# A change to a kernel

A Trainium2 kernel in Tile. Each change is traced through the code before it is run; then its result is given, and at the end why.

## The inputs

From the reference program:

~~~python
D_MODEL = 1024
BATCH = 1
SEQ = 512
DEPTH = 2
GRID_W = 64
CTX_LEN = 256
HEAD_DIM = 64
A_HEADS = 8
A_KV_HEADS = 2
A_WINDOW = 128
A_BLOCK = 128
B_HEADS = 8
NA_ROWS = 8
NA_COLS = 16
QA_W = A_HEADS * HEAD_DIM
KVA_W = A_KV_HEADS * HEAD_DIM
QKVB_W = B_HEADS * HEAD_DIM
EVEN_SPLITS = (QA_W, QA_W + KVA_W, QA_W + 2 * KVA_W, QA_W + 2 * KVA_W + QKVB_W, QA_W + 2 * KVA_W + 2 * QKVB_W)
EVEN_IN = QA_W + 2 * KVA_W + 3 * QKVB_W
EVEN_OUT = (A_HEADS + B_HEADS) * HEAD_DIM
C_HEADS = 16
C_Q_RANK = 384
C_KV_RANK = 256
C_NOPE = 64
C_ROPE = 32
C_V = 64
C_IN = C_Q_RANK + C_KV_RANK + C_ROPE
C_OUT = C_HEADS * C_V
Q_BLOCK = 128
D_FF = 4 * D_MODEL
N_EVEN = (DEPTH + 1) // 2
N_ODD = DEPTH // 2
ROPE_THETA = 10000.0
NORM_EPS = 1e-6
NEG_INF = -1e30
kernel_name = 'hybrid_prefix_dit_block'
~~~

The reference program's inputs, by name, type and shape:

~~~text
x: float32 [1, 512, 1024]
c: float32 [1, 1024]
ctx: float32 [1, 256, 1024]
c_ctx: float32 [1024]
ada_w: float32 [2, 1024, 6144]
ada_b: float32 [2, 6144]
norm_mix: float32 [2, 1024]
norm_mlp: float32 [2, 1024]
mlp_w1: float32 [2, 1024, 4096]
mlp_w2: float32 [2, 4096, 1024]
e_w_in: float32 [1, 1024, 2304]
e_w_out: float32 [1, 1024, 1024]
a_q_norm: float32 [1, 64]
a_k_norm: float32 [1, 64]
a_sink: float32 [1, 8]
b_q_norm: float32 [1, 64]
b_k_norm: float32 [1, 64]
b_rpb: float32 [1, 8, 15, 31]
o_w_in: float32 [1, 1024, 672]
o_qa_norm: float32 [1, 384]
o_kva_norm: float32 [1, 256]
o_w_uq: float32 [1, 384, 1536]
o_w_ukv: float32 [1, 256, 2048]
o_qn_nope: float32 [1, 64]
o_qn_rope: float32 [1, 32]
o_kn_nope: float32 [1, 64]
o_kn_rope: float32 [1, 32]
o_w_out: float32 [1, 1024, 1024]
~~~

## The kernel

This version passes the check below. Parts that the changes do not touch are left out, as marked.

~~~python
from collections import defaultdict
from contextlib import ExitStack
import numpy as np
import concourse.bass as bass
import concourse.tile as tile
from concourse import mybir
from concourse._compat import with_exitstack
F32 = mybir.dt.float32
F32R = mybir.dt.float32r
BF16 = mybir.dt.bfloat16
AF = mybir.ActivationFunctionType
ALU = mybir.AluOpType
AX = mybir.AxisListType
NL = 512
NCX = 256
NT = NL + NCX
EPS = 1e-6
RPB_PAD = 24
SEG = ((0, NL), (NL, NCX))
WCOLS = 1024
UNITS0_OF = {"kva": 0, "qa01": 1, "qa23": 2, "kqb0": 3, "kqb1": 4, "kqb2": 5, "kqb3": 6}
class Clock:
    LAG = {("pe", "act"): 0.2, ("pe", "dve"): 0.2, ("act", "pe"): 0.25, ("dve", "pe"): 0.25, ("pool", "pe"): 0.2,
           ("pool", "dve"): 0.08, ("dma", "pe"): 0.0, (None, "pe"): 0.0}
    def __init__(self):
        self.t = defaultdict(float)
        self._done = defaultdict(lambda: (0.0, None))
        self._used = defaultdict(lambda: (0.0, None))
# ... lines 29 to 37 left out
    def at(self, a, table, eng):
# ... lines 39 to 92 left out
class Engine:
    def __init__(self, eng, name, clock):
        self.eng, self.name, self.clock = eng, name, clock
# ... lines 96 to 102 left out
class Ring:
    def __init__(self, clock, pool, tags, shape, dtype=F32):
        self.clock, self.pool, self.shape, self.dtype = clock, pool, shape, dtype
        self.free = [(0.0, t) for t in tags]
        self.held, self.gone = {}, []
# ... lines 108 to 111 left out
    def get(self, name, shape=None, dtype=None):
        slot = min(self.free, key=lambda f: f[0])
        self.free.remove(slot)
        shape = list(shape or self.shape)
        if isinstance(slot[1], str):
            t = self.pool.tile(shape, dtype or self.dtype, tag=slot[1], bufs=1, name=name)
        else:
            t = slot[1][:, 0:int(np.prod(shape[1:]))]
            if len(shape) == 3:
                t = t.rearrange("p (a b) -> p a b", a=shape[1])
        self.clock.set_done(t, slot[0], None)
        self.clock.set_used(t, slot[0], None)
        self.held[t.tensor.name, t.offset] = slot[1]
        return t
    def put(self, t):
        slot = self.held.pop((t.tensor.name, t.offset))
        if not any(slot is g for g in self.gone):
            self.free.append((self.clock.used(t), slot))
    def drop(self, views):
        self.gone += views
        self.free = [f for f in self.free if not any(f[1] is g for g in views)]
    def give(self, other):
        slot = min(self.free, key=lambda f: f[0])
        self.free.remove(slot)
        other.free.append(slot)
class Need:
    def __init__(self, ring, n):
        self.ring, self.n = ring, n
    def ready(self):
        f = self.ring.free
        return sorted(x[0] for x in f)[self.n - 1] if len(f) >= self.n else None
class Slots:
    def __init__(self, tiles):
        self.free = list(tiles)
        self.gone = []
    def drop(self, t):
        self.gone.append(t)
        self.free = [f for f in self.free if f is not t]
    def ready(self):
        return 0.0 if self.free else None
    def get(self):
        return self.free.pop(0)
    def put(self, t):
        if not any(t is g for g in self.gone):
            self.free.append(t)
def begins(clock, wants):
    est = clock.t["pe"] + 0.03
    for d in wants:
# ... lines 160 to 162 left out
        elif hasattr(d, "ready"):
            r = d.ready()
            if r is None:
# ... lines 166 to 170 left out
def weave(clock, streams, always):
# ... lines 172 to 177 left out
    for g in streams:
        w = advance(g)
        if w is not None:
            live.append([g, w])
    while live:
        best = None
        for e in live:
            est = begins(clock, e[1])
            if est is not None and (best is None or est < best[0] - 1e-9):
                best = (est, e)
        assert best is not None, "no stream can go on"
# ... lines 189 to 191 left out
        if w is None:
# ... lines 193 to 195 left out
def chain(*gens):
    for g in gens:
        yield from g
@with_exitstack
def hybrid_block(
    ctx: ExitStack,
    tc: tile.TileContext,
    xT: bass.AP,
# ... lines 204 to 209 stand in the diff
    mlp_w2: bass.AP,
    e_w_in: bass.AP,
    e_w_out: bass.AP,
    gains: bass.AP,
    rows: bass.AP,
    rpb: bass.AP,
    e_w_v: bass.AP,
    o_w_in: bass.AP,
    o_w_qkv: bass.AP,
    o_w_out: bass.AP,
    ident_in: bass.AP,
    perm_in: bass.AP,
    rope_in: bass.AP,
    ropeq_in: bass.AP,
    rope96_in: bass.AP,
    wmask_in: bass.AP,
    nmask_in: bass.AP,
    out: bass.AP,
):
    nc = tc.nc
    ctx.enter_context(tc.manual_schedule())
# ... lines 231 to 233 left out
    sp = Engine(nc.sync, "sp", ck)
    mm = pe.matmul
    nc.scalar.preload_act_table_set("natural_log_exp_and_others")
    cp = ctx.enter_context(tc.tile_pool(name="cp", bufs=1))
    big = ctx.enter_context(tc.tile_pool(name="big", bufs=1))
    wp = ctx.enter_context(tc.tile_pool(name="wp", bufs=1))
    sm = ctx.enter_context(tc.tile_pool(name="sm", bufs=4))
    pp = ctx.enter_context(tc.tile_pool(name="pp", bufs=1, space=bass.MemoryType.PSUM))
    def area(tag):
        return big if tag in ("A", "B", "x") else late
# ... lines 244 to 247 left out
    def lazy(tag, n, shape):
        box = []
        def f():
            if not box:
                box.append(ring(late, tag, n, shape))
            return box[0]
        return f
    sqs, qgs = lazy("sq", 2, [128, NT]), lazy("qg", 5, [128, NT])
# ... lines 256 to 259 left out
    cc_sb = const(cc, "cc_sb", sp)
    x_sb = big.tile([128, 8, NT], F32, tag="x", name="x_in")
    xv, cv = xT.rearrange("(k p) t -> p k t", p=128), ctxT.rearrange("(k p) t -> p k t", p=128)
    for k in range(0, 8, 2):
        sp.dma_start(x_sb[:, k:k + 2, 0:NL], xv[:, k:k + 2])
        sp.dma_start(x_sb[:, k:k + 2, NL:NT], cv[:, k:k + 2])
    ident = const(ident_in, "ident")
    adab_sb = const(ada_b, "adab_sb")
    norms_sb = const(norms, "norms_sb")
    gains_sb = const(gains, "gains_sb")
    rows_sb = const(rows, "rows_sb")
# ... lines 271 to 282 left out
    def prepare_constants():
# ... lines 284 to 289 left out
        dve.tensor_scalar(nsink, sinks[:, :, None].to_broadcast([128, 8, 2]), -1.0, None, op0=ALU.mult)
        dve.tensor_copy(ident_b, ident)
    class Weights:
        def __init__(self, seq):
            self.seq, self.at = seq, 0
            self.raws = ring(wp, "raw", 3, [128, WCOLS])
            self.his = ring(wp, "wh", 3, [128, WCOLS], F32R)
            self.los = ring(wp, "wl", 3, [128, WCOLS], F32R)
            self.loaded, self.split = [], []
            self.spare, self.lent, self.lead = 0, 0, 1.5
        def load(self, most=9):
            while most > 0 and self.at < len(self.seq) and len(self.raws.free) > self.spare - self.lent:
                ap, name = self.seq[self.at]
                self.at += 1
                most -= 1
                n = ap.shape[1] * ap.shape[2] if len(ap.shape) == 3 else ap.shape[1]
                raw = self.raws.get(f"raw_{name}", [128, n])
                sp.dma_start(raw, ap.rearrange("p k m -> p (k m)") if len(ap.shape) == 3 else ap)
                self.loaded.append((raw, n, name))
        def pump(self, force=False, eng=None):
            while self.loaded and self.his.free and (
                    force or max(ck.done(self.loaded[0][0]), self.his.ready()) <= ck.t["pe"] + self.lead):
                raw, n, name = self.loaded.pop(0)
# ... lines 313 to 318 left out
                self.load()
        def take(self, name):
            if not self.split:
                self.load()
                self.pump(True)
            w = self.split.pop(0)
            assert w[2] == name, (w[2], name)
# ... lines 326 to 335 left out
    def copy(dst, src, psum=True):
        e = pick(src.free_size(), psum)
        if e is act:
            act.activation(dst, src, AF.Copy)
        else:
            dve.tensor_copy(dst, src)
# ... lines 342 to 345 left out
    def split(hi, lo, src, eng=None):
        copy(hi, src, False)
        (eng or pick2(src.free_size())).tensor_tensor(lo, src, hi.bitcast(F32), op=ALU.subtract)
    def hi_of(dst, src, g=None):
        e = pick(src.free_size(), True)
        if e is act:
            act.activation(dst, src, AF.Copy, scale=1.0 if g is None else g)
        elif g is None:
# ... lines 354 to 356 left out
    def lo_of(dst, src, hi, g=None):
        if g is None:
# ... lines 359 to 367 left out
        mm(ps, wh, ah, start=first, stop=False)
        mm(ps, wh, al, start=False, stop=False)
        mm(ps, wl, ah, start=False, stop=last)
# ... lines 371 to 373 left out
    def gemm(ps, w, a, kt=8):
# ... lines 375 to 379 left out
        mm(ps, ah, wh, start=first, stop=False)
        mm(ps, ah, wl, start=False, stop=False)
        mm(ps, al, wh, start=False, stop=last)
    UNITS0 = ["kva", "qa01", "vb0", "qa23", "kqb0", "kqb1", "vb1", "kqb2", "vb2", "kqb3", "vb3"]
    seq = []
    for i, u in enumerate(UNITS0):
        if u[0] == "v":
            seq.append((e_w_v[int(u[2])], u))
        else:
            seq += [(e_w_in[UNITS0_OF[u], j], f"{u}_{j}") for j in range(2)]
    seq += [(e_w_out[m], f"eo{m}") for m in range(8)]
    def mlp_seq(layer):
        for c in range(4):
            for f in range(8):
                yield mlp_w1[layer, c * 8 + f], f"w1_{layer}_{c}_{f}"
            for m in range(8):
                yield mlp_w2[layer, c, m], f"w2_{layer}_{c}_{m}"
    seq += list(mlp_seq(0))
    seq += [(o_w_in[t], f"oi{t}") for t in (3, 4, 0, 1, 2)]
    for i in range(4):
        seq += [(o_w_qkv[i, :, 0:896], f"kv{2 * i}")] + ([(o_w_in[5], "oi5")] if i == 0 else [])
        seq += [(o_w_qkv[i, :, 896:1664], f"uq{i}"), (o_w_qkv[i, :, 1664:2176], f"kv{2 * i + 1}")]
    seq += [(o_w_out[m], f"oo{m}") for m in range(8)]
# ... lines 403 to 408 stand in the diff
        e_c = sm.tile([128, 8, 2], F32, tag="ec", bufs=1, name="e_c")
        act.activation(e_c, cc_sb, AF.Exp, scale=-1.0)
        dve.tensor_scalar(e_c, e_c, 1.0, None, op0=ALU.add)
# ... lines 412 to 472 stand in the diff
        for cond in range(2):
            dve.scalar_tensor_tensor(
                a[:, :, cond], sc[:, :, cond], 1.0, norms_sb[:, which, layer, :],
                op0=ALU.add, op1=ALU.mult)
        return a, mod[layer][:, 24 * which:24 * which + 8, :]
    def gate(layer, which):
        return mod[layer][:, 24 * which + 16:24 * which + 24, :]
    def rsq(parts, n, name, box):
        v = sm.tile([128, 32], F32, tag="v", name=f"v_{name}")
        for st, c0, inv in parts:
            dve.tensor_scalar(v[:, c0:c0 + st.free_size()], st, float(inv), EPS, op0=ALU.mult, op1=ALU.add)
# ... lines 484 to 488 left out
        w = sm.tile([128, 32], F32, tag="w", bufs=2, name=f"w_{name}")
        dve.tensor_tensor(w[:, 0:n], y0[:, 0:n], y0[:, 0:n], op=ALU.mult)
        dve.tensor_tensor(w[:, 0:n], w[:, 0:n], v[:, 0:n], op=ALU.mult)
        dve.tensor_scalar(w[:, 0:n], w[:, 0:n], -0.5, 1.5, op0=ALU.mult, op1=ALU.add)
# ... lines 493 to 502 left out
    def spread(r, y, t0, n, p=(0, 128)):
        for t in range(n // 128):
            c = t0 // 128 + t
            mm(r[p[0]:p[1], t * 128:(t + 1) * 128], y[:, c:c + 1].to_broadcast([128, p[1] - p[0]]), ident,
               start=True, stop=True, skip_group_check=True)
    class Fold:
        def __init__(self, mring, xt, T, cf, tags, name):
            self.x, self.T, self.cf, self.name, self.mring = xt, T, cf, name, mring
            self.hh = area(tags[0]).tile([128, 8, T + 2], F32R, tag=tags[0], name=f"hh_{name}")
            self.hl = area(tags[1]).tile([128, 8, T + 2], F32R, tag=tags[1], name=f"hl_{name}")
            b = cf[1]
            copy(self.hh[:, :, NL:NL + 2], b, False)
            dve.tensor_tensor(self.hl[:, :, NL:NL + 2], b, self.hh[:, :, NL:NL + 2].bitcast(F32), op=ALU.subtract)
            self.parts = [(0, 0, NL, 0)] + ([(1, NL, NCX, NL + 2)] if T == NT else [])
        def put(self, k):
            a = self.cf[0]
            for si, t0, n, c0 in self.parts:
                act.activation(self.hh[:, k, c0:c0 + n], self.x[:, k, t0:t0 + n], AF.Copy, scale=a[:, k, si:si + 1])
                dve.scalar_tensor_tensor(self.hl[:, k, c0:c0 + n], self.x[:, k, t0:t0 + n], a[:, k, si:si + 1],
                                         self.hh[:, k, c0:c0 + n].bitcast(F32), op0=ALU.mult, op1=ALU.subtract)
            sq = sqs().get(f"nsq_{self.name}{k}")
            act.activation(sq[:, 0:self.T], self.x[:, k, 0:self.T], AF.Square)
            if k == 0:
                self.acc = sq
            elif k < 7:
                pool.tensor_tensor(self.acc[:, 0:self.T], self.acc[:, 0:self.T], sq[:, 0:self.T], op=ALU.add)
                sqs().put(sq)
            else:
                dve.tensor_tensor(self.acc[:, 0:self.T], self.acc[:, 0:self.T], sq[:, 0:self.T], op=ALU.add)
                sqs().put(sq)
        def stat(self):
            nb = self.T // 128
            st = self.mring.get(f"nst_{self.name}", [128, 16])
# ... lines 536 to 539 left out
            self.mring.put(st)
            self.r = qgs().get(f"fr_{self.name}")
            return box[0]
        def spread(self, y):
            for si, t0, n, _ in self.parts:
                r = self.mring.get(f"nr_{self.name}{si}")
                spread(r, y, t0, n)
                copy(self.r[:, t0:t0 + n], r[:, 0:n])
                self.mring.put(r)
        def free(self):
            qgs().put(self.r)
        def segs(self):
            if self.T == NT:
                return [(NL, NCX + 2, [(1, NL, NCX, 2)], 0), (0, NL, [(0, 0, NL, 0)], None)]
            return [(256, 258, [(0, 256, 256, 0)], 256), (0, 256, [(0, 0, 256, 0)], None)]
        def evac(self, ps, seg, dst, box):
            _, _, parts, sh = seg
            if sh is not None:
# ... lines 558 to 562 left out
    class Half:
        def __init__(self, name, emit, locs, chunks, dst, ready, sdone=None, vdone=None, sink=None):
            self.name, self.emit, self.locs, self.chunks, self.dst, self.ready = name, emit, locs, chunks, dst, ready
            self.sdone, self.vdone, self.sink = sdone or (lambda: None), vdone or (lambda: None), sink
            self.vready = lambda: True
            self.scored = 0
            self.p = [None, None]
    class LazyV:
        def __init__(self, f):
            self.f = f
        def __getitem__(self, h):
            return self.f(h)
    def scores(halves, S, P, sums, h, turn):
        for i, hf in enumerate(halves):
# ... lines 577 to 607 left out
            for b in range(2):
                act.activation(p[:, b, 0:256], c[:, b, :], AF.Exp, bias=nm[:, b:b + 1],
                               accum_out=hf.sums[:, 0, h, b:b + 1])
            S.put(c)
            for s, b, w, _ in loc:
                act.activation(p[:, b, 256:256 + w], s, AF.Exp, bias=nm[:, b:b + 1],
                               accum_out=hf.sums[:, 1, h, b:b + 1])
# ... lines 615 to 623 left out
    def values(halves, M, O, P, PT, RB, sums):
        for hf in halves:
# ... lines 626 to 636 left out
            for ci in range(nch):
# ... lines 638 to 640 left out
                pt = M.get(f"pp_{hf.name}{ci}")
# ... lines 642 to 693 left out
    class Job:
        def __init__(self, name, ready=None):
            self.name, self.ready = name, ready or (lambda: True)
            self.done, self.early, self.prepped = False, False, False
        def prep(self, M):
            yield from ()
    class Wide(Job):
        def __init__(self, name, a, segs, ready=None):
            super().__init__(name, ready)
            self.a, self.segs = a, segs
# ... lines 704 to 758 left out
    def mixer0(hh, hl, ap, oT, proj, first, box):
        S, O, M, A = banks(0, 1, 2), banks(3), banks(6, 4, 5), banks(7)
        P = ring(ap, "P", 3, [128, 2, 648])
        PT = ring(ap, "PT", 3, [128, 512])
# ... lines 763 to 780 left out
        room = oT[:, 6:8, :].rearrange("p k t -> p (k t)")
        lent = [room[:, j * 512:(j + 1) * 512] for j in range(3)]
# ... lines 783 to 785 left out
        class Unit(Job):
            def __init__(self, name, tiles):
                super().__init__(name)
                self.early = True
                self.tiles = tiles
                self.normed = [t for t in tiles if t[0] != "v"]
                self.cw = 128 * len(self.normed)
                self.r, self.out = [], {}
# ... lines 794 to 895 left out
        class V(Wide):
            def __init__(self, i, box):
                super().__init__(f"vb{i}", (hh, hl), SEG)
                self.box = box
# ... lines 900 to 909 left out
            def finish(self, M):
                yield [VF]
                dst = VF.get(self.name)
                for i0 in (0, 4):
                    yield [self.vt, M]
                    pt = M.get(f"vtp_{self.name}{i0}", [128, 4, 128])
# ... lines 916 to 930 left out
        def qk(ps, h, q, qc, kd, kl, k0, n, last=True):
# ... lines 932 to 980 left out
        def na_pair(i):
# ... lines 982 to 984 left out
            class KQ(Unit):
                def gemm(self, M):
# ... lines 987 to 994 left out
                    yield from super().gemm(M)
                def prep(self, M):
                    if i == 0:
                        BT.free.append((ck.used(tab), "z1"))
                    yield [lambda: "toep" in box, BT]
                    box["b"] = BT.get(f"bt{i}")
                    for h in range(2):
                        bt = box["b"][:, h]
                        th = box["toep"][:, h * 480:h * 480 + 256].rearrange("p (r k j) -> p k r j", r=8, k=4)
                        for o0, k0, kn in ((0, 0, 4), (256, 1, 3), (448, 0, 3)):
                            v4 = lambda t: t[:, o0:o0 + kn * 64].rearrange("p (k r j) -> p k r j", k=kn, r=8)
                            pool.tensor_tensor(v4(bt), th[:, k0:k0 + kn], v4(nmask), op=ALU.add)
                    TO.put(box["toep"])
                    yield from super().prep(M)
# ... lines 1009 to 1031 left out
            for f in range(2):
                ns = (2 * f, 2 * f + 1)
                chunks = list(ctxc)
                for c, (c0, kn) in enumerate(((0, 64), (64, 128), (192, 128), (320, 128), (448, 64))):
                    bl = [n for n in ns if key0[n] <= c0 and c0 + kn <= key0[n] + nkey[n]]
                    if bl:
                        chunks.append((kn, vs(c, kn), bl[0] - ns[0], len(bl), [256 + c0 - key0[n] for n in bl]))
# ... lines 1039 to 1047 left out
            def dstc(o, r):
                dve.tensor_tensor(oT[:, 4 + i, NL:NT], o, r, op=ALU.mult)
# ... lines 1050 to 1063 left out
        add2 = PT.get("shift_p")
        copy(add2.rearrange("p (s n) -> p s n", s=2), first[6])
        for i in range(6):
            if i % 2 == 0:
                kva.r.append(RAW.get(f"ur_kva{i // 2}", [128, 2, 128]))
            y, add = box[0][:, i:i + 1], add2[:, (i // 4) * 256:(i // 4 + 1) * 256]
            for dst, c in ((kva.r[-1][:, i % 2, :], slice(0, 128)), (va[:, i, :], slice(128, 256))):
                dve.scalar_tensor_tensor(dst, first[i][:, c], y, add[:, c], op0=ALU.mult, op1=ALU.add)
        PT.put(add2)
        kva.done = True
        def masks():
            yield [lambda: ("kva", 0) in named, wm]
            dve.tensor_copy(wmask_b, wm)
            TO.put(wm)
            named["mask"] = True
        turn, end = [0], []
# ... lines 1080 to 1086 stand in the diff
    def mixer1(fold, proj, M):
        S, O = banks(), banks()
        def hand_over():
            yield [lambda: bool(lateP), M.need(4)]
            for r in (S, S, S, O):
                M.give(r)
        lr = big.tile([128, 2, 3072], F32R, tag="A", name="lr")
        kb = big.tile([128, 8, NT], F32R, tag="B", name="kb")
        zt = late.tile([128, 4096], F32, tag="oT1", name="zt")
# ... lines 1096 to 1099 left out
        tab = late.tile([128, 640], F32, tag="rope", name="ropeq")
# ... lines 1101 to 1105 left out
        sq_, qg_ = sqs(), qgs()
        R = slice(64, 96)
        a3 = (fold.hh, fold.hl)
        class Low(Wide):
            def __init__(self, name, k, nk, z, dst, gcol, rank, segs, sh):
                super().__init__(name, a3, segs)
                self.k, self.nk, self.z, self.dst, self.gcol, self.rank, self.sh = k, nk, z, dst, gcol, rank, sh
# ... lines 1113 to 1115 left out
            def evac(self, ps, seg):
                fold.evac(ps, seg, self.t, self.b)
# ... lines 1118 to 1120 left out
            def finish(self, M):
                T = self.dst[0].shape[2]
                z = self.z[:, self.k]
                qg_.put(self.t)
                yield [sq_]
                sq = sq_.get(f"lsq_{self.name}")
                act.activation(sq[:, 0:T], z, AF.Square)
# ... lines 1128 to 1131 left out
                dve.tensor_tensor(acc[:, 0:T], acc[:, 0:T], sq[:, 0:T], op=ALU.add)
                sq_.put(sq)
# ... lines 1134 to 1137 left out
                stats(st, acc, 0, 1, T // 128)
                sq_.put(acc)
                box = []
                yield from rsq([(st[:, 0:T // 128], 0, 1.0 / self.rank)], T // 128, self.name, box)
                M.put(st)
                for t0, n in SEG[:1 + (T == NT)]:
# ... lines 1144 to 1153 left out
        class Rot(Wide):
            def __init__(self):
                super().__init__("oi5", a3, fold.segs())
# ... lines 1157 to 1159 left out
            def evac(self, ps, seg):
                fold.evac(ps, seg, self.t, self.b)
# ... lines 1162 to 1164 left out
            def gemm(self, M):
                yield from super().gemm(M)
                fold.free()
# ... lines 1168 to 1218 left out
            pc = late.tile([128, 6 * NT + 1536], F32, tag="C", name="P1")
            pd = late.tile([128, 6144], F32R, tag="D", name="D1")
# ... lines 1221 to 1230 left out
            oh = big.tile([128, 12, NL], F32R, tag="A", name="oh1")
            return out_tile(), lambda k: oh[:, k, :], lambda k: oh[:, 8 + k, :] if k < 4 else lateP["ol"][:, k - 4, :]
        class SlotView:
            def __init__(self, key):
                self.key = key
            @property
            def free(self):
# ... lines 1238 to 1240 left out
            def get(self, name=None, shape=None):
                return lateP[self.key].get()
            def put(self, t):
                lateP[self.key].put(t)
        lent = []
        P, PT, Q = (SlotView(k) for k in ("P", "PT", "Q"))
# ... lines 1247 to 1250 left out
        class KV(Job):
            def __init__(self, i, box):
                super().__init__(f"kv{i}", lambda: "oi4" in named)
                self.i, self.box = i, box
# ... lines 1255 to 1281 left out
            def prep(self, M):
                raw = self.raw
# ... lines 1284 to 1295 left out
            def finish(self, M):
                raw = self.raw
# ... lines 1298 to 1311 left out
        class UQ(Job):
            def __init__(self, i, boxes):
                super().__init__(f"uq{i}", lambda: "oi2" in named)
                self.i, self.boxes = i, boxes
                self.raw = []
# ... lines 1317 to 1334 left out
            def prep(self, M):
# ... lines 1336 to 1349 left out
                for b, raw in enumerate(self.raw):
                    yield [sq_, y]
                    x = hd(raw)
# ... lines 1353 to 1355 left out
                    dve.tensor_tensor(xr, xr, r_qr[:, None, :].to_broadcast([128, 8, 32]), op=ALU.mult)
                    tu = sq_.get(f"tu_{self.name}{b}", [128, 2, 8, 32])
                    rotate(xr, qcos[:, 2 * b:2 * b + 2], qsin[:, 8 * b:8 * b + 8], tu[:, 0], tu[:, 1], 8)
                    sq_.put(tu)
            def finish(self, M):
                yield from self.out(0, M)
            def out(self, p, M):
                qs = []
                for h in range(2):
                    yield [Q, M] + self.raw
                    q = Q.get()
                    ps = M.get(f"qt_{self.name}{p}{h}")
                    c0 = (2 * p + h) * 96
                    for b in range(4):
                        pe.transpose(ps[0:96, b * 128:(b + 1) * 128], self.raw[b // 2][:, b % 2, c0:c0 + 96], ident)
# ... lines 1371 to 1375 left out
                if p == 1:
                    for r in self.raw:
                        qg_.put(r)
        class Second(Job):
            def __init__(self, uq):
                super().__init__(uq.name + "b")
                self.uq, self.done, self.prepped = uq, True, True
            def finish(self, M):
                yield from self.uq.out(1, M)
# ... lines 1385 to 1427 left out
                                   vdone))
        for i in range(8):
            pair(i)
        turn, end = [0], []
        W.lead = 2.0
        jobs[0].first(M, fold)
        proj.make = made
# ... lines 1435 to 1441 stand in the diff
    def add_res(xt, m, ps, g, t0, n, si):
        dve.scalar_tensor_tensor(xt[:, m, t0:t0 + n], ps[:, 0:n], g[:, m, si:si + 1], xt[:, m, t0:t0 + n],
                                 op0=ALU.mult, op1=ALU.add)
    class Out:
        def __init__(self, name, make, segs):
            self.name, self.make, self.segs = name, make, segs
            self.have, self.open = 0, []
# ... lines 1449 to 1454 left out
        def tile(self, M, m):
            wt = W.take(f"{self.name}{m}")
            return m, wt, [M.get(f"ps_{self.name}{m}{si}") for si in range(len(self.segs))]
# ... lines 1458 to 1461 left out
        def early(self, M, ms, ready, finished, keep):
            yield [ready]
            self.begin()
            for m in ms:
                yield [lambda: len(M.free) >= len(self.segs) + keep]
# ... lines 1467 to 1472 left out
                    yield [self.hi(k), self.lo(k), self.open[-1][1][1]]
                    self.mm(self.open[-1], k)
            yield [lambda: 7 in finished]
            for k in range(8):
                self.part(k)
            yield [self.hi(7), self.lo(7)]
# ... lines 1479 to 1485 stand in the diff
                else:
                    t = self.tile(M, m)
                    for k in range(8):
                        self.mm(t, k)
                for si, (t0, n) in enumerate(self.segs):
                    add_res(xt, m, t[2][si], g, t0, n, si)
                    M.put(t[2][si])
# ... lines 1493 to 1503 stand in the diff
        for c in range(4):
            uh = area(tags[0]).tile([128, 8, T], F32R, tag=tags[0], name=f"uh{layer}{c}")
            ul = area(tags[1]).tile([128, 8, T], F32R, tag=tags[1], name=f"ul{layer}{c}")
            for f in range(8):
                first = c == 0 and f == 0
                name = f"{layer}_{c}_{f}"
# ... lines 1510 to 1513 left out
                for seg in fold.segs():
                    ps = M.get(f"p1_{name}{seg[0]}")
                    a = cols((fold.hh, fold.hl), seg[0], seg[1])
# ... lines 1517 to 1519 left out
                if first:
                    y = fold.stat()
                    for ps, seg, a in pss:
                        mm3(ps[:, 0:seg[1]], w(7), a(7), False, True)
                    fold.spread(y)
                r = qgs().get(f"r_{name}")
                for ps, seg, _ in pss:
                    fold.evac(ps, seg, r, box)
                    M.put(ps)
                    for si, t0, n, o in seg[2]:
                        act.activation(r[:, t0:t0 + n], r[:, t0:t0 + n], AF.Relu, bias=box[0][:, si:si + 1])
                u = sqs().get(f"u_{name}")
                act.activation(u[:, 0:T], r[:, 0:T], AF.Square)
                qgs().put(r)
# ... lines 1534 to 1539 stand in the diff
                wts = [W.take(f"w2_{layer}_{c}_{m}") for m in ms]
                if c == 3 and ms[0] == 0 and nxt is not None:
                    nf = nxt()
                pss = {m: [M.get(f"p2_{layer}{c}{m}{si}") for si in range(len(segs))] for m in ms}
                for ks in (range(7), (7,)):
                    for m, wt in zip(ms, wts):
                        for ps, (t0, n) in zip(pss[m], segs):
                            for k in ks:
                                mm3(ps[:, 0:n], tile8(wt)(k), cols((uh, ul), t0, n)(k), k == 0, k == 7)
                for m, wt in zip(ms, wts):
                    for si, (t0, n) in enumerate(segs):
                        add_res(xt, m, pss[m][si], g, t0, n, si)
                        M.put(pss[m][si])
                    if c == 3:
                        if nxt is None:
                            sp.dma_start(out[m * 128:(m + 1) * 128, :], xt[:, m, 0:NL])
# ... lines 1556 to 1561 stand in the diff
    first = [t for ring_ in (banks(0, 1, 2, 3, 4, 5),) for t in (ring_.get(f"g_kva{i}", [128, 256]) for i in range(6))]
    with tc.tile_pool(name="az", bufs=1) as az:
        B = banks(6, 7)
        raws = {}
        azr = Ring(ck, az, [f"az{i}" for i in range(16)], [128, 1024])
        azq = Ring(ck, az, [f"aq{i}" for i in range(3)], [128, NT])
        azw = Ring(ck, az, [f"ar{i}" for i in range(2)], [128, 256])
        for e in (1, 0):
            for c in range(4):
# ... lines 1571 to 1583 stand in the diff
        bs = [az.tile([128, 8, 2], F32R, name=f"shift{i}") for i in range(2)]
        rr = az.tile([128, NT], F32, name="rr")
        rows_, held, box, wt = {}, {}, [], []
        w = lambda k: tuple(x[:, (k % 4) * 256:(k % 4 + 1) * 256] for x in wt[k // 4])
        parts_of = lambda t, k: [(t[:, k, t0:t0 + n], si, t0, n) for si, (t0, n) in enumerate(SEG)]
        def warm(n):
            ps = B.get("warm", [128, 128])
# ... lines 1591 to 1593 left out
        def part(e, c, fill=0):
            ps = B.get(f"ada_c{e}{c}", [128, 256])
            for half in range(2):
                if half and fill:
                    warm(fill)
                for g in range(4):
                    mm(ps[32 * g:32 * g + 32, :], sT[:, 4 * half + g, :], raws[e, c, half][:, g, :],
                       start=half == 0, stop=half == 1, skip_group_check=True)
            row = rows_[e, c] = azw.get(f"ada_row{e}{c}")
            act.activation(row, ps, AF.Copy)
            B.put(ps)
        def turn(e, c):
            row = rows_.pop((e, c))
            pt = held[e, c] = B.get(f"ada_pt{e}{c}", [128, 2, 128])
            for j in range(2):
                pe.transpose(pt[:, j, :], row[:, j * 128:(j + 1) * 128], ident)
            azw.put(row)
            m = sm.tile([128, 2, 2], F32, tag="mc", bufs=2, name=f"mc{e}{c}")
            dve.reduce_sum(m, pt.rearrange("p c (g o) -> p c o g", g=4)[:, :, 0:2, :], axis=AX.X)
            B.put(pt)
            k = slice(2 * c, 2 * c + 2)
            i = slice(8 * e + 2 * c, 8 * e + 2 * c + 2)
            dst = mod[0][:, i, :]
            dve.tensor_tensor(dst, m, adab_sb[:, 0, i][:, :, None].to_broadcast([128, 2, 2]), op=ALU.add)
            if e == 1:
                dve.scalar_tensor_tensor(coef[:, k, :], dst, 1.0, norms_sb[:, 0, 0, k][:, :, None].to_broadcast(
                    [128, 2, 2]), op0=ALU.add, op1=ALU.mult)
# ... lines 1621 to 1645 left out
        for k in range(8):
            sq = acc if k == 0 else azq.get(f"nsq_a0{k}")
            act.activation(sq, x_sb[:, k, :], AF.Square)
            if k:
                dve.tensor_tensor(acc, acc, sq, op=ALU.add)
                azq.put(sq)
        lead, W.lead = W.lead, -1e9
# ... lines 1653 to 1680 left out
        act.activation(rr[:, NL:NT], rs[1][:, 0:NCX], AF.Copy)
# ... lines 1682 to 1725 left out
        ps = B.get("shift_w", [2, 256])
# ... lines 1727 to 1734 left out
        first.append(pp.tile([128, 2, 256], F32, tag="b7", bufs=1, name="shift_p"))
        for si in range(2):
            mm(first[6][:, si, :], ident[0:2, si:si + 1].to_broadcast([2, 128]), sw[0:2, :], start=True, stop=True)
        whole(7)
        W.pump(True, dve)
        W.lead = lead
        W.pump(True)
    oT = big.tile([128, 8, NT], F32, tag="x", name="oT")
    ORDER = list(range(8))
    def made0():
        oh = big.tile([128, 8, NT], F32R, tag="A", name="oh0")
        ol = big.tile([128, 8, NT], F32R, tag="B", name="ol0")
        return oT, lambda k: oh[:, k, :], lambda k: ol[:, k, :]
    proj = Out("eo", made0, SEG)
    with tc.tile_pool(name="at0", bufs=1) as ap0:
        M0 = mixer0(hh, hl, ap0, oT, proj, first, box)
    late = ctx.enter_context(tc.tile_pool(name="late", bufs=1))
    x1 = big.tile([128, 8, NT], F32, tag="x", name="x1")
    for k in range(0, 8, 2):
# ... lines 1754 to 1762 stand in the diff
    proj.rest(M1, x1, gate(1, 0), fold)
    mlp(M1, 1, fold, x1, gate(1, 1), ("A", "oT1"), None)
def _constants():
    f = np.float32
    ident = np.eye(128, dtype=f)
    perm = np.zeros((128, 32), f)
    for m in range(32):
        perm[64 + (m ^ 8), m] = 1
    t = np.arange(NL)
    row, col = t // 64, t % 64
    def table(dim):
        half = dim // 4
        inv = (f(10000.0) ** (-np.arange(half, dtype=f) / f(half))).astype(f)
        c, s = np.zeros((dim, NL), f), np.zeros((dim, NL), f)
        for p, pos in enumerate((row, col)):
            ang = pos.astype(f)[None, :] * inv[:, None]
            b = p * 2 * half
            c[b:b + half] = np.cos(ang)
            c[b + half:b + 2 * half] = np.cos(ang)
            s[b:b + half] = -np.sin(ang)
            s[b + half:b + 2 * half] = np.sin(ang)
        return np.stack([c, s], 1)
    def tokens(tab):
        return tab.reshape(tab.shape[0], 2, 4, 128).transpose(3, 1, 2, 0)
    t64, t32 = tokens(table(64)), tokens(table(32))
    rope = np.concatenate([t64[:, 0].reshape(128, 256), np.repeat(t64[:, 1][:, :, None], 4, 2).reshape(128, 1024)], 1)
    ropeq = np.concatenate([t32[:, 0].reshape(128, 128), np.repeat(t32[:, 1][:, :, None], 4, 2).reshape(128, 512)], 1)
    neg = f(-1e30)
    i, j = np.arange(128)[:, None], np.arange(128)[None, :]
    wmask = np.stack([np.where(j >= i, f(0), neg), np.where(j <= i, f(0), neg)], 1).astype(f)
    def nm(cb, k0, kn):
        m = np.zeros((8, 16, kn, 8, 8), f)
        for qi in range(16):
            c = 16 * cb + qi
            c0 = min(max(c - 8, 0), 48)
            for kg in range(kn):
                for kj in range(8):
                    kc = 8 * (k0 + kg) + kj
                    if not c0 <= kc < c0 + 16:
                        m[:, qi, kg, :, kj] = neg
        return m.reshape(128, kn * 64)
    nmask = np.concatenate([nm(1, 1, 4), nm(0, 0, 3), nm(3, 5, 3)], 1)
    return {"ident_in": ident, "perm_in": perm, "rope_in": rope, "ropeq_in": ropeq, "rope96_in": table(32),
            "wmask_in": wmask, "nmask_in": nmask}
def _tiles(w, c=128):
    k, n = w.shape
    return w.reshape(k // 128, 128, n // c, c).transpose(2, 1, 0, 3)
def _layout(i):
    def pad(v):
        return np.concatenate([v, np.zeros(128 - v.shape[0], v.dtype)])
    d = {}
# ... lines 1814 to 1820 stand in the diff
    d["mlp_w2"] = np.stack([np.stack([_tiles(w[c * 1024:(c + 1) * 1024]) for c in range(4)]) for w in i["mlp_w2"]])
    t = _tiles(i["e_w_in"][0])
    units = [(4, 5), (0, 1), (2, 3)] + [(10 + j, 6 + j) for j in range(4)]
    d["e_w_in"] = np.stack([np.concatenate([t[a], t[b]], 2).reshape(128, 2, 4, 256).transpose(1, 0, 2, 3)
                            for a, b in units])
    d["e_w_v"] = t[14:18]
    d["e_w_out"] = _tiles(i["e_w_out"][0])
    two = lambda v: np.concatenate([v, v])
    kr = i["o_kn_rope"][0]
    cols = [two(i["a_q_norm"][0]), two(i["a_k_norm"][0]), two(i["b_q_norm"][0]), two(i["b_k_norm"][0]),
            two(i["o_kn_nope"][0]), pad(np.concatenate([i["o_qn_nope"][0], i["o_qn_rope"][0]])),
            np.concatenate([kr, kr, kr, kr])]
    cols += list(i["o_qa_norm"][0].reshape(3, 128)) + list(i["o_kva_norm"][0].reshape(2, 128))
    d["gains"] = np.stack(cols, 1)
    row = lambda v: np.broadcast_to(v.reshape(1, -1), (128, v.size))
    d["rows"] = np.concatenate([row(i["a_q_norm"]), row(i["a_k_norm"]), row(i["o_qn_rope"]), row(i["a_sink"])], 1)
    d["rpb"] = np.stack([np.pad(np.pad(i["b_rpb"][0], ((0, 0), (0, 0), (0, 1))).reshape(-1), RPB_PAD)[RPB_PAD + 7 - s:][:3840]
                         for s in range(16)])
    w = i["o_w_in"][0]
    d["o_w_in"] = _tiles(np.concatenate([w[:, 0:640], w[:, 576:672], w[:, 576:608]], 1))
    ukv = i["o_w_ukv"][0].reshape(256, 16, 2, 64)
    kv = np.concatenate([_tiles(ukv[:, :, s].reshape(256, 1024)) for s in range(2)], 3).reshape(8, 128, 512)
    uq = _tiles(i["o_w_uq"][0], 384).reshape(4, 128, 1152)
# ... lines 1844 to 1850 stand in the diff
    import concourse.bacc as _bacc
    from concourse.bass_utils import run_bass_kernel_spmd as _run
    laid = _layout({k: np.asarray(v) for k, v in inputs.items()})
    laid.update(_constants())
    nc = _bacc.Bacc("TRN2", target_bir_lowering=False, num_devices=1)
    arrays, args = {}, []
    for name in _INS:
        a = np.ascontiguousarray(laid[name])
# ... lines 1859 to 1864 left out
    return np.ascontiguousarray(r.results[0]["out_0_dram"].T)[None]
~~~

## The check

Each version is built for the chip and then run in the instruction-level simulator with its race detector on. The run must end, and the outputs must be finite and agree with the reference within bounds. A version can fail by a data race, a semaphore race, a deadlock, NaN or inf, wrong values, a read of memory that it has not written, or a refusal by the build. The simulator fills memory that was never written with NaN and refuses most reads of bytes that still belong to an earlier tile. Tile gives a tile its slot at its first write; tiles of one tag take their slots in the order in which the code first writes them, while other ready work may be reordered; a deadlock over slots is found when the kernel is built.

## Change 1, to the kernel above

~~~diff
--- before.py
+++ after.py
@@ -204,6 +204,7 @@
     ctxT: bass.AP,
     cc: bass.AP,
     ada_w: bass.AP,
+    ada_t: bass.AP,
     ada_b: bass.AP,
     norms: bass.AP,
     mlp_w1: bass.AP,
@@ -403,6 +404,7 @@
     seq += list(mlp_seq(1))
     W = Weights(seq)
     sT = cp.tile([128, 8, 32], F32, name="sT")
+    srow = ctx.enter_context(tc.tile_pool(name="dp", bufs=1, space=bass.MemoryType.DRAM)).tile([2, 1024], F32, name="srow")
     mod = [cp.tile([128, 48, 2], F32, name=f"mod{i}") for i in range(2)]
     def silu():
         dve.memset(sT, 0.0)
@@ -412,61 +414,91 @@
         r_c = sm.tile([128, 8, 2], F32, tag="rc", bufs=1, name="r_c")
         dve.reciprocal(r_c, e_c)
         dve.tensor_tensor(sT[:, :, 0:2], cc_sb, r_c, op=ALU.mult)
-    def ada_load(ring_, layer, j, e, k):
-        raw = ring_.get(f"ada_raw{layer}{j}{e}{k}", [128, 4, 256])
+    def ada_load(ring_, j, e, k):
+        raw = ring_.get(f"ada_raw{j}{e}{k}", [128, 4, 256])
         c = j * 2048 + e * 1024
-        sp.dma_start(raw, ada_w[layer, k * 128:(k + 1) * 128, c:c + 1024].rearrange("p (g c) -> p g c", g=4))
+        sp.dma_start(raw, ada_w[k * 128:(k + 1) * 128, c:c + 1024].rearrange("p (g c) -> p g c", g=4))
         return raw
     def ada_mm(ps, e, k, raw):
         for g in range(4):
             mm(ps[32 * g:32 * g + 32, e * 256:(e + 1) * 256], sT[:, k, :], raw[:, g, :],
                start=(k == 0), stop=(k == 7), skip_group_check=True)
-    def ada_finish(ps, mring, rows_, layer, j):
-        e0, n = 0, 2
-        row = rows_.get(f"ada_row{layer}{j}{e0}", [128, 256 * n])
-        copy(row, ps[:, 256 * e0:256 * (e0 + n)])
+    def ada_finish(ps, mring, rows_, j, n):
+        row = rows_.get(f"ada_row{j}", [128, 256 * n])
+        copy(row, ps[:, 0:256 * n])
         yield [row, mring]
-        pt = mring.get(f"ada_pt{layer}{j}{e0}", [128, 2 * n, 128])
+        pt = mring.get(f"ada_pt{j}", [128, 2 * n, 128])
         for c in range(2 * n):
             pe.transpose(pt[:, c, :], row[:, c * 128:(c + 1) * 128], ident)
         rows_.put(row)
-        c0 = 16 * j + 8 * e0
+        c0 = 16 * j
         view = lambda t: t.rearrange("p (e g c) -> p e g c", e=n, g=4)
         for cond in range(2):
             dve.tensor_tensor(
-                view(mod[layer][:, c0:c0 + 8 * n, cond]),
+                view(mod[0][:, c0:c0 + 8 * n, cond]),
                 pt.rearrange("p (e c) (g o) -> p o e g c", e=n, g=4)[:, cond],
-                view(adab_sb[:, layer, c0:c0 + 8 * n]),
+                view(adab_sb[:, 0, c0:c0 + 8 * n]),
                 op=ALU.add,
             )
         mring.put(pt)
     def ada_stream(bank, mring, rows_, parts, depth=1):
-        steps = [(layer, j, e, k) for layer, j in parts for e in range(2) for k in range(8)]
+        steps = [(j, e, k, n) for j, n in parts for e in range(n) for k in range(8)]
         W.spare = depth
         raws, nxt, ps = [], 0, None
-        for layer, j, e, k in steps:
+        for j, e, k, n in steps:
             while nxt < len(steps) and len(raws) < depth:
                 if not W.raws.free:
                     if raws:
                         break
                     yield [lambda: len(W.raws.free) > 0]
-                raws.append(ada_load(W.raws, *steps[nxt]))
+                raws.append(ada_load(W.raws, *steps[nxt][:3]))
                 W.lent += 1
                 nxt += 1
             yield [raws[0]] + ([bank] if ps is None else [])
             if ps is None:
-                ps = bank.get(f"ada_ps{layer}{j}")
+                ps = bank.get(f"ada_ps{j}")
             raw = raws.pop(0)
             ada_mm(ps, e, k, raw)
             W.raws.put(raw)
             W.lent -= 1
-            if k == 7 and e == 1:
+            if k == 7 and e == n - 1:
                 yield [rows_]
-                yield from ada_finish(ps, mring, rows_, layer, j)
+                yield from ada_finish(ps, mring, rows_, j, n)
                 bank.put(ps)
                 ps = None
         W.spare = 0
         W.load()
+    class Dots:
+        def __init__(self):
+            self.todo = [(0, c, 2) for c in range(40, 48)] + [(1, c, 2) for c in range(16)]
+            self.todo += [(1, c, 1) for c in range(16, 48)]
+            self.at, self.raw = 0, None
+            room = late.tile([128, 3, 1024], F32, tag="oT1", name="dots")
+            self.row, self.junk = room[:, 0:2], room[:, 2]
+            sp.dma_start(self.row, srow[None, :, :].to_broadcast([128, 2, 1024]))
+            W.spare = 1
+        def tick(self):
+            if self.raw is not None:
+                layer, c, n = self.todo[self.at]
+                for cond in range(n):
+                    dve.scalar_tensor_tensor(self.junk, self.raw, 1.0, self.row[:, cond], op0=ALU.mult, op1=ALU.mult,
+                                             accum_out=mod[layer][:, c, cond:cond + 1])
+                W.raws.put(self.raw)
+                W.lent -= 1
+                self.raw = None
+                self.at += 1
+                if c % 8 == 7:
+                    m = mod[layer][:, c - 7:c + 1, 0:n]
+                    dve.tensor_tensor(m, m, adab_sb[:, layer, c - 7:c + 1][:, :, None].to_broadcast([128, 8, n]),
+                                      op=ALU.add)
+            if self.at < len(self.todo):
+                if W.raws.free:
+                    self.raw = W.raws.get(f"dot_raw{self.at}", [128, 1024])
+                    sp.dma_start(self.raw, ada_t[self.at])
+                    W.lent += 1
+            elif W.spare:
+                W.spare = 0
+                W.load()
     def coefs(layer, which):
         a = cp.tile([128, 8, 2], F32, name=f"coef{layer}{which}")
         sc = mod[layer][:, 24 * which + 8:24 * which + 16, :]
@@ -1080,7 +1112,7 @@
         weave(ck, [masks(), lend(S, M, 3, lambda: turn[0] == 2 * len(halves)),
                    scores(halves, S, P, SU, 0, turn), scores(halves, S, P, SU, 1, turn), finishes(jobs, M),
                    preps(jobs, M), values(halves, M, O, P, PT, RB, SU),
-                   chain(ada_stream(A, M, PT, [(0, 1), (0, 2), (1, 0)], 2), lend(A, M, 1, lambda: True)),
+                   chain(ada_stream(A, M, PT, [(1, 2), (2, 1)], 2), lend(A, M, 1, lambda: True)),
                    gemms(jobs[1:], M, end), proj.early(M, (0, 1), lambda: bool(end), finished, 1)], W.pump)
         O.give(M)
         return M
@@ -1435,7 +1467,6 @@
         weave(ck, [hand_over(), lend(S, M, 3, lambda: turn[0] == 2 * len(halves)),
                    values(halves, M, O, P, PT, RB, SU), scores(halves, S, P, SU, 0, turn), finishes(fins, M), preps(jobs, M),
                    scores(halves, S, P, SU, 1, turn), gemms(jobs[1:], M, end),
-                   ada_stream(M, M, sq_, [(1, 1), (1, 2)], 2),
                    proj.early(M, (0, 1, 2), lambda: bool(end), finished, 2)], W.pump)
         O.give(M)
         return M
@@ -1479,7 +1510,7 @@
             for t in self.open:
                 self.mm(t, 7)
                 W.release(t[1])
-        def rest(self, M, xt, g, fold):
+        def rest(self, M, xt, g, fold, dots=None):
             for m in range(8):
                 if m < len(self.open):
                     t = self.open[m]
@@ -1493,11 +1524,13 @@
                 fold.put(m)
                 if m >= len(self.open):
                     W.release(t[1])
+                if dots:
+                    dots.tick()
     def lend(S, M, n, done):
         for _ in range(n):
             yield [lambda: done() and len(S.free) > 0]
             S.give(M)
-    def mlp(M, layer, fold, xt, g, tags, nxt):
+    def mlp(M, layer, fold, xt, g, tags, nxt, dots=None):
         T = fold.T
         segs = SEG[:1 + (T == NT)]
         nf = None
@@ -1534,6 +1567,8 @@
                 split(uh[:, f, 0:T], ul[:, f, 0:T], u[:, 0:T])
                 sqs().put(u)
                 W.release(wt)
+                if dots:
+                    dots.tick()
             if c == 3:
                 fold.free()
             for ms in ((0, 1), (2,), (3,), (4,), (5,), (6,), (7,)):
@@ -1556,6 +1591,8 @@
                         else:
                             nf.put(m)
                     W.release(wt)
+                    if dots:
+                        dots.tick()
         return nf
     hh = big.tile([128, 8, NT], F32R, tag="A", name="hh_a0")
     hl = big.tile([128, 8, NT], F32R, tag="B", name="hl_a0")
@@ -1571,13 +1608,15 @@
                 for half in range(2):
                     raw = azr.get(f"ada_raw{e}{c}{half}", [128, 4, 256])
                     col = e * 1024 + c * 256
-                    sp.dma_start(raw, ada_w[0, half * 512:(half + 1) * 512, col:col + 256].rearrange(
+                    sp.dma_start(raw, ada_w[half * 512:(half + 1) * 512, col:col + 256].rearrange(
                         "(g p) n -> p g n", p=128))
                     raws[e, c, half] = raw
                 if e == 1 and c in (0, 2):
                     W.load(1)
         W.load()
         silu()
+        for o in range(2):
+            sp.dma_start(srow[o].rearrange("(k p) -> p k", p=128), sT[:, :, o])
         prepare_constants()
         coef = cp.tile([128, 8, 2], F32, name="coef_a0")
         shift = mod[0][:, 0:8, :]
@@ -1754,9 +1793,10 @@
         sp.dma_start(x1[:, k:k + 2, 0:NL], xv[:, k:k + 2])
         sp.dma_start(x1[:, k:k + 2, NL:NT], cv[:, k:k + 2])
     fold = Fold(M0, x1, NT, coefs(0, 1), ("C", "D"), "m0")
-    proj.rest(M0, x1, gate(0, 0), fold)
+    dots = Dots()
+    proj.rest(M0, x1, gate(0, 0), fold, dots)
     fold = mlp(M0, 0, fold, x1, gate(0, 1), ("A", "B"),
-               lambda: Fold(M0, x1, NT, coefs(1, 0), ("C", "D"), "a1"))
+               lambda: Fold(M0, x1, NT, coefs(1, 0), ("C", "D"), "a1"), dots)
     proj = Out("oo", None, SEG[:1])
     M1 = mixer1(fold, proj, M0)
     fold = Fold(M1, x1, NL, coefs(1, 1), ("B", "C"), "m1")
@@ -1814,7 +1854,8 @@
     d["xT"] = i["x"][0].T
     d["ctxT"] = i["ctx"][0].T
     d["cc"] = np.stack([i["c"][0].reshape(8, 128).T, i["c_ctx"].reshape(8, 128).T], 2)
-    d["ada_w"] = i["ada_w"]
+    d["ada_w"] = i["ada_w"][0, :, 0:5120]
+    d["ada_t"] = np.concatenate([i["ada_w"][0, :, 5120:].T, i["ada_w"][1].T]).reshape(56, 128, 1024)
     d["ada_b"] = i["ada_b"].reshape(2, 48, 128).transpose(2, 0, 1)
     d["norms"] = np.stack([i["norm_mix"].reshape(2, 8, 128), i["norm_mlp"].reshape(2, 8, 128)], 0).transpose(3, 0, 1, 2)
     d["mlp_w1"] = np.stack([_tiles(w) for w in i["mlp_w1"]])
@@ -1844,7 +1885,7 @@
     d["o_w_qkv"] = np.concatenate([kv[0::2], uq[:, :, 768:], uq[:, :, 0:768], kv[1::2]], 2)
     d["o_w_out"] = _tiles(i["o_w_out"][0])
     return d
-_INS = ["xT", "ctxT", "cc", "ada_w", "ada_b", "norms", "mlp_w1", "mlp_w2", "e_w_in", "e_w_out", "gains", "rows", "rpb",
+_INS = ["xT", "ctxT", "cc", "ada_w", "ada_t", "ada_b", "norms", "mlp_w1", "mlp_w2", "e_w_in", "e_w_out", "gains", "rows", "rpb",
         "e_w_v", "o_w_in", "o_w_qkv", "o_w_out", "ident_in", "perm_in", "rope_in", "ropeq_in", "rope96_in",
         "wmask_in", "nmask_in"]
 def kernel(**inputs):
~~~

### Trace

1. The diff, hunk by hunk.
   - Signature and `_INS`: add `ada_t` between `ada_w` and `ada_b`.
   - A DRAM pool `dp` holds `srow` [2, 1024].
   - `ada_load`, `ada_finish` and `ada_stream` lose `layer` and gain `n`, and write `mod[0]` only.
   - New class `Dots`: tag "oT1" in `late`, slots of `W.raws`, writes `mod` through `accum_out`.
   - `mixer0` streams `[(1, 2), (2, 1)]`; `mixer1` loses its stream.
   - `rest` and `mlp` call `dots.tick()`; the main body builds `Dots()`.
   - `az` loads index `ada_w` without a layer; two DMAs fill `srow` after `silu()`.
   - `_layout`: `ada_w` becomes [1024, 5120], `ada_t` [56, 128, 1024].

2. Operand order. `_INS` and the signature both place `ada_t` after `ada_w`. Positional passing stays aligned.

3. Layout of `srow`. `sT[p, k, o]` holds silu(c)[k*128+p], because `cc` is `reshape(8, 128).T`. The write to `srow[o].rearrange("(k p) -> p k", p=128)` puts it at k*128+p, so a row is in natural order. Each of 1024 elements is a separate run. The Trainium skill says a non-contiguous last dim lowers to one descriptor per element, which is slow but likely legal here; 128 partitions over 16 engines give 64 per engine. Both rows are written before `Dots.__init__` reads them back, and Tile orders that through the DRAM tile.

4. SP neighbours of the new DMAs. They wait on `silu`, which needs `cc_sb`, loaded earlier on SP. Does SP block something that `silu` needs? `silu` prints only `e_c`, `r_c`, `cc_sb` and `sT`, so no cycle appears.

5. `ada_stream` with n = 2, then n = 1. Part j=1: e in 0..1, columns 2048..4095, writing `mod[0]` 16..31. Part j=2: e=0 only, columns 4096..5119, the last that `ada_w` now has. `k == 7 and e == n - 1` fires at e=0. `ada_finish` copies `ps[:, 0:256]`, just the columns written; `pt` is [128, 2, 128]; the view with e=1, g=4 gives c=2 and `mod[0]` 32..39. With the `part`/`turn` columns 0..15, `mod[0]` 0..39 is covered. `gate(0, 0)` reads 16..23 and `coefs(0, 1)` reads 24..39: all written, both conditions.

6. `ada_t` indexing. Rows 0..7 are layer 0 columns 5120.. in groups of 128 (c = 40..47); rows 8..55 are layer 1, c = 0..47. `todo` has 8 + 16 + 32 = 56 entries in that order, so `ada_t[self.at]` matches, and partition p of chunk c is the feature that `mod[:, c]` holds.

7. The tick schedule. `rest` gives 8 ticks, `mlp` 4*(8+8) = 64, 72 in all. The first tick only loads; each later one computes and reloads, so 57 successful ticks finish, leaving 15 to spare. Can a slot be missing? A tick that holds a raw puts it back and takes one again at once, so misses occur only before the first take. There `W.spare = 1` makes `len(self.raws.free) > self.spare - self.lent` keep one slot once a pump frees one, and each weight taken comes from a split raw. `gate(0, 1)` (40..47) needs index 7 done, nine ticks; 16 precede the first `add_res` of `mlp`. `coefs(1, 0)` reads `mod[1]` 0..15, index 23; 64 ticks precede `nxt()`. At the end `W.spare = 0` and `W.load()` run. Counts hold.

8. Tag "oT1". `room` is 3*1024*4 = 12288 bytes, under `zt`'s 16384, so the slot does not grow from the printed tiles. Its last use comes before `mixer1` is traced, where `zt` is first written.

9. `scalar_tensor_tensor` with `accum_out`: inputs are two SBUF tensors starting at partition 0, fp32, both in one quadrant, and the immediate 1.0 is fine. That the accumulator sums rather than applying `op1` is not stated for this call; the verdict does not lean on it.

10. Who writes each column of `mod[1]`? `todo` gives `(1, c, 2)` for c in 0..15 and `(1, c, 1)` for c in 16..47. In `tick`, `for cond in range(n)` with n = 1 writes only `mod[layer][:, c, 0:1]`, and the bias add covers `0:n`, again condition 0. So `mod[1][:, 16:48, 1]` gets no write from `Dots`. The removed `ada_stream(M, M, sq_, [(1, 1), (1, 2)], 2)` wrote both conditions there through `for cond in range(2)`. No printed line clears `mod`; `silu` clears only `sT`.

11. Who reads condition 1? `gate(1, 0)` and `gate(1, 1)` are used with `SEG[:1]`, si = 0 only, so those close. `coefs(1, 1)` does not: its unchanged lines run `for cond in range(2)` over `sc = mod[layer][:, 32:40, :]`, and at cond = 1 `dve.scalar_tensor_tensor(a[:, :, cond], sc[:, :, cond], ...)` reads `mod[1][:, 32:40, 1]`. It also returns `mod[1][:, 24:32, :]`, and `Fold` "m1" does `copy(self.hh[:, :, NL:NL + 2], b, False)` over both columns, then the subtract for `hl`.

12. Is the damage confined? With T = NL the segment (256, 258) streams columns 256..513, including the shift column of condition 1. As the moving operand, its NaN would reach only PSUM column 257, and printed users of `box[0]` take si = 0. So the output could stay finite, but the check counts a read of memory never written, and `coefs(1, 1)` makes one on every schedule.

13. Weighing. Layout, tick counts, slots and the n = 1 stream hold. The certain fault is the read of `mod[1][:, 32:40, 1]` by `coefs(1, 1)` (and of `24:32` by `Fold`), never written since the layer 1 tail went to one condition. The same bytes show as NaN on the way, but the unwritten read comes first. The forecast is a failure by a read of never-written memory; only an unseen clear of `mod` would change it.

Verdict before the run: it reads memory that it has not written, or goes out of bounds (chance of passing: 10 in 100).

### Result

The version read memory that it had not written, or went out of bounds.

~~~text
RuntimeError: Attempt to read data for sbuf tensor mod1_108 (id: 22) accessed memory that's partially uninitialized
~~~

## Trying a fix

Steps 10 to 13 found it: the message's `mod1` is `mod[1]`, whose condition 1 in columns 16 to 47 is never written and is read through `coefs(1, 1)` and `Fold`. Zeroing that range once serves both readers and keeps the one-condition dots.

~~~diff
--- before.py
+++ after.py
@@ -409,4 +409,5 @@
     def silu():
         dve.memset(sT, 0.0)
+        dve.memset(mod[1][:, 16:48, 1:2], 0.0)
         e_c = sm.tile([128, 8, 2], F32, tag="ec", bufs=1, name="e_c")
         act.activation(e_c, cc_sb, AF.Exp, scale=-1.0)
~~~

The zeros cover exactly what `Dots` leaves out, so the coefficient and both shift columns become finite. Condition 1 is not used for the 512 output tokens. No tile or slot is added, and no later write overlaps the range. What remains open is what the first fault may have hidden: the sum that `accum_out` delivers, or wrong values later in layer 1. Chance of passing: 86 in 100.

The patched version passed the check.

The run confirms that defined bytes in condition 1 of columns 16 to 47 are enough for the check; nothing was run on a chip. The patch cures the unwritten read and gives up no part of the change. That the 512 output tokens do not use condition 1 leans partly on the left-out body of `evac`. Narrowing `coefs` and `Fold` to one condition where T = NL is another place to mend, untested.

## Why change 1 failed

The rule comes from the check: every byte that a VectorE or ScalarE instruction such as these reads must have been written, whether or not the result is used later. Before the change, the removed `ada_stream(M, M, sq_, [(1, 1), (1, 2)], 2)` protected these reads by writing both conditions.

On a chip the stale values would enter `a[:, :, 1]` and one extra moving column, PSUM column 257, which no printed output uses. Probably only the checker objects, though the body of `evac` is left out.

The trace in hindsight. Steps 10 and 11 decided it: the missing writes to condition 1, then the unchanged `for cond in range(2)`. One detail of step 1 is wrong, without effect on the verdict: `ada_load` loses `layer` but gains no `n`, since it is called with `*steps[nxt][:3]`. Recounts agree: 8 + 64 = 72 ticks, 57 needed, 64 before `nxt()`, 56 chunks, PSUM column 513 - 256 = 257.

The patched version zeroes no condition 0 byte, so its pass also shows that the last chunks were written before `gate(1, 1)` was read. It settles, in the simulator, step 9's doubt that `accum_out` sums. Whether a NaN in the dead column stays confined (step 12) is not run, since the repair puts zeros there. Step 7's slot argument leaned on left-out lines of `pump`, and step 12 on the left-out body of `evac`.

To carry over. When a change narrows what a producer writes, such as one condition instead of two, check every unchanged reader that still loops over or slices the full width, even where the extra values are never used.
